# A change to a kernel

A Trainium2 kernel in raw Bass. Each change is traced through the code before it is run; then its result is given, and at the end why.

## The inputs

From the reference program:

~~~python
D_MODEL = 2048
BATCH = 1
SEQ = 256
DEPTH = 1
GRID_W = 64
CTX_LEN = 256
RWKV_HEADS = 16
RWKV_HEAD_DIM = 64
RWKV_WIDTH = RWKV_HEADS * RWKV_HEAD_DIM
DECAY_LORA = 96
ICL_LORA = 96
GATE_LORA = 64
RWKV_GN_EPS = 64e-5
GLA_HEADS = 4
GLA_KEY_DIM = 128
GLA_VAL_DIM = 256
GLA_QK_WIDTH = GLA_HEADS * GLA_KEY_DIM
GLA_V_WIDTH = GLA_HEADS * GLA_VAL_DIM
GLA_GATE_LORA = 16
GLA_TAU = 16.0
GLA_CHUNK = 64
GLA_NORM_EPS = 1e-5
D_FF_RAW = -(-8 * D_MODEL // 3)
D_FF = -(-D_FF_RAW // 256) * 256
NORM_EPS = 1e-6
RWKV_SPLITS = (RWKV_WIDTH, RWKV_WIDTH, RWKV_WIDTH, DECAY_LORA, DECAY_LORA, ICL_LORA, ICL_LORA, GATE_LORA)
GLA_SPLITS = (GLA_QK_WIDTH, GLA_QK_WIDTH, GLA_V_WIDTH, GLA_V_WIDTH, GLA_GATE_LORA, GLA_GATE_LORA)
RWKV_IN = sum(RWKV_SPLITS)
MIX_IN = RWKV_IN + sum(GLA_SPLITS)
N_IN = MIX_IN + 2 * D_MODEL
kernel_name = 'hybrid_rwkv7_gla_gated_dit_block'
~~~

The reference program's inputs, by name, type and shape:

~~~text
x: float32 [1, 256, 2048]
c: float32 [1, 2048]
ctx: float32 [1, 256, 2048]
c_ctx: float32 [2048]
ada_w: float32 [1, 2048, 12288]
ada_b: float32 [1, 12288]
norm_pre_mix: float32 [1, 2048]
norm_post_mix: float32 [1, 2048]
norm_pre_ffn: float32 [1, 2048]
norm_post_ffn: float32 [1, 2048]
w_in: float32 [1, 2048, 10720]
shift_mu: float32 [1, 3520]
rwkv_w0: float32 [1, 2, 1024]
rwkv_w2: float32 [1, 2, 96, 1024]
rwkv_a0: float32 [1, 2, 1024]
rwkv_a2: float32 [1, 2, 96, 1024]
rwkv_g2: float32 [1, 64, 1024]
rwkv_k_k: float32 [1, 1024]
rwkv_k_a: float32 [1, 1024]
rwkv_r_k: float32 [1, 16, 64]
rwkv_ln_g: float32 [1, 1024]
rwkv_ln_b: float32 [1, 1024]
w_rwkv_up: float32 [1, 1024, 2048]
gla_alpha_up: float32 [1, 2, 16, 512]
gla_alpha_b: float32 [1, 2, 512]
gla_norm_g: float32 [1, 1024]
w_gla_up: float32 [1, 1024, 2048]
w_out: float32 [1, 2048, 2048]
ffn_w_gate: float32 [1, 2048, 5632]
ffn_w_up: float32 [1, 2048, 5632]
ffn_w_down: float32 [1, 5632, 2048]
~~~

## The kernel

This version passes the check below. Parts that the changes do not touch are left out, as marked.

~~~python
import math
from contextlib import ExitStack
import concourse.bass as bass
from concourse import mybir
D = 2048
SEQ = 256
CTX = 256
GRID_W = 64
GRID_H = SEQ // GRID_W
RH, RD = 16, 64
RW = RH * RD
LORA = 96
GLORA = 64
GH, GK, GV = 4, 128, 256
GQW, GVW = GH * GK, GH * GV
GLR = 16
FF = 5632
P = 128
# ... lines 19 to 23 left out
C = 64
# ... lines 25 to 51 left out
KH = 8
# ... lines 53 to 91 left out
    def alloc(stack, name, shape, dt=f32):
        return stack.enter_context(nc.sbuf_tensor(name, shape, dt))
# ... lines 94 to 166 left out
        def halves(t, n):
            return t // 2 + n if isinstance(t, int) else t.i * (t.per // 2) + (t.const // 2 + n)
# ... lines 169 to 217 left out
def phase_inputs(nc, A, env):
    alloc, psum, sem, Ring, col = (env[k] for k in ("alloc", "psum", "sem", "Ring", "col"))
# ... lines 220 to 232 left out
    for name, rows in PARAM_ROWS:
# ... lines 234 to 239 left out
        q, at = COL[name], 0
# ... lines 241 to 270 left out
    CW = 512
# ... lines 272 to 278 left out
        xt = alloc(st, "xt", [P, 2, D])
# ... lines 280 to 286 left out
        rows = alloc(st, "ada_rows", [4, 2, CW])
# ... lines 288 to 347 left out
                def turn(n):
                    pe.wait_ge(s_xt[n % 2], 16 * (n // 2 + 1))
                    for g in range(4):
                        b = 4 * n + g
                        if b >= 2:
                            pe.wait_ge(s_fm, b - 1)
                        for f in range(4):
                            last = pe.transpose(p_xT[b % 2][:, f * P:(f + 1) * P],
                                                xt[:, n % 2, (4 * g + f) * P:(4 * g + f + 1) * P], ident[:])
                        last.then_inc(s_xT, 1)
# ... lines 358 to 515 left out
    alloc, psum, sem, Ring = (env[k] for k in ("alloc", "psum", "sem", "Ring"))
# ... lines 517 to 530 left out
        low = alloc(st, "p_low", [P, 2, SEQ])
# ... lines 532 to 690 left out
LATE_STEPS = {0: [(1, 0, 0, cg) for cg in range(2)],
# ... lines 692 to 700 left out
        alloc, sem = env["alloc"], env["sem"]
# ... lines 702 to 720 left out
    def load(self, eng, seg, i, lo, hi, back=0):
# ... lines 722 to 742 left out
        nc, alloc = env["nc"], env["alloc"]
# ... lines 744 to 748 left out
        alloc, sem = env["alloc"], env["sem"]
        self.first, self.tiles, self.banks = first, tiles, banks
# ... lines 751 to 760 left out
        at = MIX_IN + P * (self.first + t)
# ... lines 762 to 788 left out
def phase_rwkv_pre(nc, A, out, env):
    alloc, psum, sem, col, px = (env[k] for k in ("alloc", "psum", "sem", "col", "px"))
# ... lines 791 to 815 left out
    with ExitStack() as st:
# ... lines 817 to 846 left out
        with nc.Block() as block:
# ... lines 848 to 935 left out
            def _(act):
# ... lines 937 to 955 left out
                def gate(j):
# ... lines 957 to 959 left out
                    act.activation(post[:, j % 2, 1, :], pgate, ACT.Copy).then_inc(s_post, 1)
# ... lines 961 to 1076 left out
def phase_rwkv_scan(nc, A, out, env):
    alloc, psum, sem = (env[k] for k in ("alloc", "psum", "sem"))
    shared_d, r_d, dir_d, y_d = (env[k] for k in ("shared_d", "r_d", "dir_d", "y_d"))
    U8 = PAIRS
    GROW = 5
    names = {}
    def sm(name, d):
        if (name, d) not in names:
# ... lines 1085 to 1094 stand in the diff
        kkv = pair_of("kkv", [2, U8, C])
        rc = pair_of("rc", [U8, C])
        ldr = pair_of("ldr", [3, U8, C])
        b = pair_of("b", [U8, C])
# ... lines 1099 to 1164 stand in the diff
                    step[name](*at, *which)
            go("prepare", c, d)
            go("grow", lev, 1 - d, 0)
            go("stage", lev, 1 - d, 1)
            go("rhs", last, d)
            go("prepare1", c, d)
            go("grow", lev, 1 - d, 1)
            go("stage", lev, 1 - d, 2)
            go("u", last, d)
# ... lines 1174 to 1184 stand in the diff
            go("close", lev, 1 - d)
            go("open", c, d)
            go("tokens", c, d)
            go("flips", c, d)
            go("inverse", lev, 1 - d)
        def run(step):
            def body(c, before, x, bx):
                last = None if before is None else (before, bx)
                half(step, 0, last, (c, x), last)
                half(step, 1, last, (c, x), (c, x))
            eng = step["engine"]
            body(0, None, False, False)
            body(1, 0, False, False)
            with eng.Fori(2, 4) as i:
                body(i, i - 1, False, False)
            body(4, 3, True, False)
            body(5, 4, True, True)
            with eng.Fori(6, 8) as i:
# ... lines 1203 to 1224 stand in the diff
                        sp.dma_start(ldr[d][:].rearrange("p a u t -> p (a u) t"), dir_d[d, :, :, bass.ds(at, C)])\
                          .then_inc(sm("in", d), 16)
                        if x:
                            if later_x(c, x):
                                sp.wait_ge(sm("q2", d), c - 4)
                            sp.dma_start(rc[d][:], r_d[:, :, bass.ds(rat, C)]).then_inc(sm("rin", d), 16)
# ... lines 1231 to 1236 left out
                sp.wait_ge(sm("ysum", 0), 8)
                sp.dma_start(y_d, y_sum[:]).then_inc(sm("stored", 0), 16)
                sp.wait_ge(sm("stored", 0), 16)
            @block.vector
            def _(dve):
                dve.memset(keep[:], 1.0).then_inc(sm("init", 0), 1)
# ... lines 1243 to 1260 stand in the diff
                    if later(c):
                        dve.wait_ge(sm("e2", d), c)
                    dve.tensor_tensor_scan(out=flat(b[d])[:, rev], data0=keep[:],
                                           data1=ldr[d][:, 0].rearrange("p u c -> p (u c)")[:, rev], initial=0.0,
                                           op0=ALU.mult, op1=ALU.add).then_inc(sm("b", d), 1)
                    dve.wait_ge(sm("b", d), c + 1)
# ... lines 1267 to 1287 stand in the diff
                            dve.wait_ge(sm("y", d), c - 4)
                        dve.wait_ge(sm("rin", d), c * 16 - 48)
                        dve.wait_ge(sm("e2", d), c + 1)
                        dve.tensor_tensor(q12[d][:, :, 1, :], rc[d][:], b[d][:], ALU.mult).then_inc(sm("q2", d), 1)
                    if later(c):
                        dve.wait_ge(sm("level", d), c * GROW)
# ... lines 1294 to 1319 stand in the diff
                    if later(c):
                        dve.wait_ge(sm("step", d), c * GROW)
# ... lines 1322 to 1361 stand in the diff
                    if later(c):
# ... lines 1363 to 1390 stand in the diff
                    act.wait_ge(sm("b_end", d), c + 1)
                    act.activation(e_end[d][:].unsqueeze(2), b_end[d][:].unsqueeze(2), ACT.Exp)\
# ... lines 1393 to 1557 stand in the diff
def phase_gla(nc, A, out, env):
    alloc, psum, sem, col, px = (env[k] for k in ("alloc", "psum", "sem", "col", "px"))
    ident, ones, yb_d = (env[k] for k in ("ident", "ones", "yb_d"))
    BT = SEQ // P
# ... lines 1562 to 1579 left out
    with ExitStack() as st:
# ... lines 1581 to 1590 left out
        vt = alloc(st, "g_vt", [P, 2 * BT, GVW])
# ... lines 1592 to 1597 left out
        S = [alloc(st, f"g_S{d}", [P, GH, GV]) for d in range(2)]
# ... lines 1599 to 1612 left out
        with nc.Block() as block:
            @block.sync
            def _(sp):
# ... lines 1616 to 1619 left out
                def rows(t0, n, lo):
                    return px[t0:t0 + n, :, lo:].rearrange("f p t -> p f t")
                sp.dma_start(kr[:], rows(T_GK, GH, 0)).then_inc(s_k, 16)
                sp.dma_start(vr[:], rows(T_GV, VT, 0)).then_inc(s_v, 16)
                gates.load(sp, 0)
                gates.load(sp, 1)
                sp.dma_start(qr[:], rows(T_GQ, GH, CTX)).then_inc(s_q, 16)
                sp.dma_start(gm[:], A["gla_masks"]).then_inc(s_mask, 16)
                sp.dma_start(gr[:], rows(T_GG, VT, CTX)).then_inc(s_g, 16)
# ... lines 1629 to 1652 left out
            def _(act):
# ... lines 1654 to 1680 left out
                for n in range(2 * VT * BT // 4):
                    act.wait_ge(s_vt, n + 1)
                    blk, f = n // 2, 4 * (n % 2)
                    act.activation(vt[:, blk, f * P:(f + 4) * P], pl[n % 4][:], ACT.Copy).then_inc(s_vtc, 1)
# ... lines 1685 to 1698 left out
                for n, (l, d) in enumerate(ORDER):
# ... lines 1700 to 1704 left out
                    if l == LEVELS - 1:
                        act.wait_ge(s_att, n + 1)
                        src, dst = (0, 1) if d == 0 else (1, 0)
                        act.activation(att[:, :, src, dst, :], pl[2 * (n % 2)][:].rearrange("p (h t) -> p h t", h=GH),
                                       ACT.Copy).then_inc(s_sel2, 1)
# ... lines 1710 to 1724 left out
            def _(dve):
                step = [0]
# ... lines 1727 to 1766 left out
                def diff(n):
# ... lines 1768 to 1774 left out
                    earlier, later = (1, 0) if d else (0, 1)
# ... lines 1776 to 1819 left out
            def _(pe):
# ... lines 1821 to 1835 left out
                for n in range(2 * VT * BT // 4):
# ... lines 1837 to 1844 left out
                    for f in range(4):
                        src = vr[:, f0 + f, blk * P:(blk + 1) * P] if blk < BT else vp[:, f0 + f, (blk - BT) * P:(blk - BT + 1) * P]
# ... lines 1847 to 1871 left out
                def level(n, kk, qq, cross):
                    if n >= 2:
                        pe.wait_ge(s_sel, 2 * min(n - 1, 2 * (LEVELS - 1)))
                    if n >= 2 * (LEVELS - 1) + 2:
                        pe.wait_ge(s_sel2, 1)
                    blocks = ([(0, 1), (1, 0)][cross[1]],) if cross else ((0, 0), (1, 1))
                    for i, (sb, tb) in enumerate(blocks):
                        for h in range(GH):
                            last = pe.matmul(pl[2 * (n % 2) + i][:, h * P:(h + 1) * P], kk[:, h, sb * P:(sb + 1) * P],
                                             qq[:, h, tb * P:(tb + 1) * P], start=True, stop=True)
                    last.then_inc(s_att, 1)
# ... lines 1883 to 1912 left out
    alloc, psum, sem, col = (env[k] for k in ("alloc", "psum", "sem", "col"))
# ... lines 1914 to 1997 left out
    alloc, psum, sem, Ring, px = (env[k] for k in ("alloc", "psum", "sem", "Ring", "px"))
# ... lines 1999 to 2008 left out
        low = alloc(st, "m_low", [P, 2, 2, 2, SEQ])
# ... lines 2010 to 2107 left out
        alloc, psum, sem = (env[k] for k in ("alloc", "psum", "sem"))
# ... lines 2109 to 2138 left out
def phase_w_out(nc, A, out, env, m, h2, slots, raw):
    alloc, psum, sem, Ring, col = (env[k] for k in ("alloc", "psum", "sem", "Ring", "col"))
# ... lines 2141 to 2148 left out
    with ExitStack() as st:
# ... lines 2150 to 2156 left out
        with nc.Block() as block:
# ... lines 2158 to 2203 left out
            def _(dve):
                step = [0]
# ... lines 2206 to 2237 left out
                def low(k):
# ... lines 2239 to 2267 left out
def phase_ffn_up(nc, A, out, env, h2, hid, raw):
    alloc, psum, sem, Ring = (env[k] for k in ("alloc", "psum", "sem", "Ring"))
# ... lines 2270 to 2274 left out
    with ExitStack() as st:
# ... lines 2276 to 2281 left out
        with nc.Block() as block:
# ... lines 2283 to 2292 left out
            def _(act):
# ... lines 2294 to 2301 left out
                def body(i):
                    for g in range(2):
                        first = isinstance(i, int) and i == 0 and g == 0
# ... lines 2305 to 2314 left out
            def _(dve):
# ... lines 2316 to 2332 left out
                def low(n, at):
# ... lines 2334 to 2336 left out
                def body(i):
                    for g in range(2):
                        first = isinstance(i, int) and i == 0 and g == 0
# ... lines 2340 to 2370 left out
def phase_ffn_down(nc, A, out, env, hid, slots, raw):
    alloc, psum, sem, Ring = (env[k] for k in ("alloc", "psum", "sem", "Ring"))
# ... lines 2373 to 2375 left out
    KQ, CW = 4, 512
    PER = FF // P // KQ
    N = D // CW * PER
    with ExitStack() as st:
        ring = Ring(st, "d", raw, T_MERGE + T_OUT + T_UP, parts=(slots, None))
        yo = alloc(st, "yo", [P, KT, SEQ])
        low = alloc(st, "d_low", [P, 2, SEQ])
        pp = [[psum(st, f"pd_{g}{f}", 512) for f in range(4)] for g in range(2)]
        with nc.Block() as block:
# ... lines 2385 to 2401 left out
            def _(dve):
                def copy(g):
                    dve.wait_ge(ring.used, PER * (g + 1))
                    for f in range(4):
                        if g or f >= 2:
                            dve.wait_ge(s_evac, 4 * g + f - 1)
                        dve.tensor_copy(low[:, f % 2], pp[g % 2][f][:, SEQ:]).then_inc(s_low, 1)
# ... lines 2409 to 2432 left out
def phase_final(nc, A, out, env):
    alloc, psum, sem, col = (env[k] for k in ("alloc", "psum", "sem", "col"))
# ... lines 2435 to 2439 left out
    with ExitStack() as st:
# ... lines 2441 to 2448 left out
        with nc.Block() as block:
# ... lines 2450 to 2461 left out
            def _(act):
# ... lines 2463 to 2466 left out
                for n in range(2 * NQ):
                    q, b = n // 2, n % 2
                    act.wait_ge(s_t, n + 1)
                    act.activation(tok[:, b, q * 512:(q + 1) * 512], pt[n % 2][:], ACT.Copy).then_inc(s_tc, 1)
# ... lines 2471 to 2501 left out
    alloc, end_phase = env["alloc"], env["end_phase"]
# ... lines 2503 to 2526 left out
def scan_masks():
# ... lines 2528 to 2530 left out
    def joins(src, dst, l, back):
        src_half, dst_half = (1, 0) if back else (0, 1)
        return (src >> l + 1 == dst >> l + 1) & (src >> l & 1 == src_half) & (dst >> l & 1 == dst_half)
    for d in range(2):
        m[:, d, 0] = i > t if d else i < t
        m[:, d, 1] = i >= t if d else i <= t
# ... lines 2537 to 2548 stand in the diff
    m = np.zeros((P, 2, 7, P), np.float32)
    for d in range(2):
# ... lines 2551 to 2564 left out
    arrays, A = {}, {}
# ... lines 2566 to 2568 left out
        A[name] = nc.dram_tensor(f"in_{name}", a.shape, mybir.dt.from_np(a.dtype), kind="ExternalInput").ap()
    for name, a in consts().items():
        arrays[name] = a
        A[name] = nc.dram_tensor(name, a.shape, f32, kind="ExternalInput").ap()
# ... lines 2573 to 2576 left out
~~~

## The check

Each version is built for the chip and then run in the instruction-level simulator with its race detector on. The run must end, and the outputs must be finite and agree with the reference within bounds. A version can fail by a data race, a semaphore race, a deadlock, NaN or inf, wrong values, a read of memory that it has not written, or a refusal by the build. The simulator fills memory that was never written with NaN and refuses most reads of bytes that still belong to an earlier tile. The race detector takes semaphore waits and drains, with what follows from them, as order. Queue order serves between TensorE's matmuls and transposes, except in the row-tile case below; on another engine it does not order a compute instruction's write after an earlier compute instruction's read, whatever the distance. It also counts as data races, when nothing orders them, two engines on one PSUM bank and 32-partition quadrant, reads included; two matmuls from different row tiles of one tiling mode into one bank and quadrant; and two Pool instructions in which different Q7 cores both read or both write the same 16 partitions, the cores being counted from each operand's start partition. A wait on an engine's compute instruction covers its earlier compute instructions. Most reads of SBUF or PSUM bytes last written under another tensor's name are refused, padding included.

## Change 1, to the kernel above

~~~diff
--- before.py
+++ after.py
@@ -1085,10 +1085,9 @@
             names[name, d] = sem(f"s_{name}_{'fb'[d]}")
         return names[name, d]
     with ExitStack() as st:
-        masks = alloc(st, "masks", [P, 2, 3, C])
+        masks = alloc(st, "masks", [P, 2, 3 + GROW, C])
+        half_eye = alloc(st, "half_eye", [P, U8, C])
         y_sum = alloc(st, "y_sum", [P, U8, SEQ])
-        masks_bd = alloc(st, "masks_bd", [P, 2, GROW + 1, 2, C])
-        half_eye = alloc(st, "half_eye", [P, P])
         eye = env["ident"]
         def pair_of(name, shape, dt=f32):
             return [alloc(st, f"{name}_{x}", [P] + shape, dt) for x in "fb"]
@@ -1099,66 +1098,57 @@
         bm = pair_of("bm", [U8, C])
         es = pair_of("es", [U8, C])
         q12 = pair_of("q12", [U8, 2, C])
-        q1_bd = pair_of("q1_bd", [U8, 2, C])
-        s1_bd = pair_of("s1_bd", [U8, 2, C])
-        s2_bd = pair_of("s2_bd", [U8, 2, C])
-        v_bd = pair_of("v_bd", [U8, 2, C])
-        u_bd = pair_of("u_bd", [U8, 2, C])
         first = pair_of("first", [U8, C])
         grown = pair_of("grown", [U8, C])
         turned = pair_of("turned", [U8, C])
-        step_bd = pair_of("step_bd", [U8, 2, C])
-        last_bd = pair_of("last_bd", [U8, 2, C])
-        cross_bd = pair_of("cross_bd", [U8, 2, C])
-        t2_bd = pair_of("t2_bd", [U8, 2, C])
+        step = pair_of("step", [U8, C])
+        cross = pair_of("cross", [U8, C])
+        xt = pair_of("xt", [U8, C])
+        t2 = pair_of("t2", [U8, C])
         r1 = pair_of("r1", [U8, C])
         r2 = pair_of("r2", [U8, C])
-        xt_bd = pair_of("xt_bd", [U8, 2, C])
         rhs = pair_of("rhs", [U8, C])
         vt = pair_of("vt", [U8, C])
-        vt_bd = pair_of("vt_bd", [U8, P])
-        s1t_bd = pair_of("s1t_bd", [U8, P])
-        s2t_bd = pair_of("s2t_bd", [U8, P])
+        s1t = pair_of("s1t", [U8, C])
+        s2t = pair_of("s2t", [U8, C])
         u = pair_of("u", [U8, C])
         S = pair_of("S", [U8, C])
-        s_bd = pair_of("s_bd", [U8, 2, C])
         e_end = pair_of("e_end", [U8])
         b_end = pair_of("b_end", [U8])
         keep = alloc(st, "keep", [P, U8 * C])
         refs = alloc(st, "refs", [P, 2])
         pa = [psum(st, f"pa{d}", 2 * U8 * C) for d in range(2)]
         pb = [psum(st, f"pb{d}", 2 * U8 * C) for d in range(2)]
-        W = U8 * C
-        def halves(bd, h):
-            return bd[64 * h:64 * h + 64, :, h, :]
+        BANK = 512
+        STRICT, INCL, LOWER, LEVEL = range(4)
+        HEAD = [slice(0, C), slice(C, P)]
         def flat(t):
             return t[:].rearrange("p u c -> p (u c)")
+        def quads(t):
+            return t.rearrange("p (b u) c -> p b u c", b=2)
+        def over_units(t):
+            return t.unsqueeze(1).unsqueeze(1).broadcast_to([P, 2, U8 // 2, C])
         def mask(n, d):
-            return masks[:, d, n, :].unsqueeze(1).broadcast_to([P, U8, C])
-        def mask_bd(n, d):
-            return masks_bd[:, d, n].unsqueeze(1).broadcast_to([P, U8, 2, C])
-        def twice(t):
-            return t.unsqueeze(2).broadcast_to([P, U8, 2, C])
-        def mask_half(n, d, h):
-            return masks[64 * h:64 * h + 64, d, n, :].unsqueeze(1).broadcast_to([64, U8, C])
-        STRICT, INCL, LOWER = range(3)
-        HEADS = GROW
-        def wide(t):
-            return t[:].rearrange("p u h c -> p u (h c)")
-        def bank(p, n):
-            return p[:, n * W:(n + 1) * W].rearrange("p (u c) -> p u c", u=U8)
+            return over_units(masks[:, d, n, :])
+        def narrow(p, part=0):
+            at = part * (BANK // 2)
+            return p[:].rearrange("p (b x) -> p b x", b=2)[:, :, at:at + BANK // 2].rearrange("p b (u c) -> p b u c", c=C)
+        def paired(p, part):
+            return p[:].rearrange("p (b u q c) -> p b u q c", b=2, q=2, c=C)[:, :, :, part, :]
+        def place(p, j, h, part=0):
+            at = (j // 4) * BANK + part * (BANK // 2) + (j % 4) * C
+            return p[HEAD[h], at:at + C]
+        def place_pair(p, j, h, n):
+            at = (j // 4) * BANK + (j % 4) * 2 * C
+            return p[HEAD[h], at:at + n * C]
         def level(d, l):
-            return bank(pb[d], l % 2)
-        def both(p):
-            return p[:].rearrange("p (u c) -> p u c", u=U8)
+            return (pb if l % 2 else pa)[d]
         def whole(c, n):
             return isinstance(c, int) and c == n
         def later(c):
             return not whole(c, 0)
         def later_x(c, x):
             return x and not whole(c, 4)
-        def needs_bd(c, x):
-            return whole(c, 3) or (x and not whole(c, 7))
         def half(step, d, last, c, lev):
             def go(name, at, *which):
                 if at and name in step:
@@ -1174,11 +1164,11 @@
             go("prepare2", c, d)
             go("grow", lev, 1 - d, 2)
             go("stage", lev, 1 - d, 3)
+            go("output", last, d)
             go("state", last, d)
             go("prepare3", c, d)
             go("grow", lev, 1 - d, 3)
             go("stage", lev, 1 - d, 4)
-            go("output", last, d)
             go("scores1", c, d)
             go("scores2", c, d)
             go("grow", lev, 1 - d, 4)
@@ -1203,22 +1193,17 @@
                 body(i, i - 1, True, True)
             half(step, 0, (7, True), None, (7, True))
             half(step, 1, (7, True), None, None)
-        CLEARED = 8
-        def clear(eng, d):
-            for t in (s1_bd, q1_bd, v_bd, u_bd, t2_bd, last_bd, S, s_bd):
-                eng.memset(t[d][:], 0.0).then_inc(sm("init", 1), 1)
         with nc.Block() as block:
             @block.sync
             def _(sp):
                 sp.dma_start(masks[:], A["scan_masks"]).then_inc(sm("masks", 0), 16)
-                sp.dma_start(masks_bd[:], A["scan_masks_bd"]).then_inc(sm("masks", 0), 16)
                 def body(c, x):
                     for d in range(2):
                         at = c * C if d == 0 else (c * -C) + (11 if x else 3) * C
                         if x:
                             rat = (c * C) - 4 * C if d == 0 else (c * -C) + 7 * C
                         if later(c):
-                            for n, count in (("v_bd", c * 2), ("s1_bd", c * 2), ("n", c), ("q1", c), ("s2_bd", c), ("bm", c)):
+                            for n, count in (("q1", c), ("bm", c), ("s2tr", c)):
                                 sp.wait_ge(sm(n, d), count)
                         sp.dma_start(kkv[d][:].rearrange("p a u t -> p (a u) t"), shared_d[:, :, bass.ds(at, C)])\
                           .then_inc(sm("in", d), 16)
@@ -1243,18 +1228,14 @@
                 dve.wait_ge(sm("init", 0), 1)
                 dve.memset(keep[:].rearrange("p (u c) -> p u c", u=U8)[:, :, 0:1], 0.0).then_inc(sm("init", 0), 1)
                 for n, v in ((0, REF), (1, -REF)):
-                    dve.memset(refs[:, n:n + 1], v)
-                dve.tensor_scalar(half_eye[:], eye[:], 0.5, None, ALU.mult).then_inc(sm("init", 0), 1)
-                clear(dve, 0)
-                for d in range(2):
-                    dve.tensor_copy(wide(cross_bd[d]), eye[:].unsqueeze(1).broadcast_to([P, U8, P]))\
-                       .then_inc(sm("init", 0), 1)
-                    for h in range(2):
-                        at = slice(64 * h, 64 * h + 64)
-                        dve.tensor_copy(first[d][at], eye[at, at].unsqueeze(1).broadcast_to([64, U8, C]))\
-                           .then_inc(sm("init", 0), 1)
-                dve.wait_ge(sm("init", 0), 9)
-                dve.wait_ge(sm("init", 1), 2 * CLEARED + 1)
+                    dve.memset(refs[:, n:n + 1], v).then_inc(sm("init", 0), 1)
+                for h in range(2):
+                    own = eye[HEAD[h], HEAD[h]]
+                    dve.tensor_scalar(half_eye[HEAD[h]], own.unsqueeze(1).broadcast_to([C, U8, C]), 0.5, None, ALU.mult).then_inc(sm("init", 0), 1)
+                    for t in cross + first:
+                        dve.tensor_copy(t[HEAD[h]], own.unsqueeze(1).broadcast_to([C, U8, C])).then_inc(sm("init", 0), 1)
+                dve.wait_ge(sm("init", 0), 14)
+                dve.wait_ge(sm("cleared", 0), 3)
                 def prepare(c, x, d):
                     rev = slice(None, None, -1 if d else 1)
                     dve.wait_ge(sm("in", d), c * 32 + 32)
@@ -1267,21 +1248,21 @@
                     dve.tensor_tensor(bm[d][:], b[d][:], ldr[d][:, 0], ALU.subtract).then_inc(sm("bm", d), 1)
                 def prepare1(c, x, d):
                     dve.wait_ge(sm("es", d), c + 1)
+                    dve.tensor_tensor(ldr[d][:, 1:3], ldr[d][:, 1:3], es[d][:].unsqueeze(1).broadcast_to([P, 2, U8, C]),
+                                      ALU.mult).then_inc(sm("s12", d), 1)
+                    dve.wait_ge(sm("e1", d), c + 1)
                     if later(c):
-                        dve.wait_ge(sm("t2r2", d), c)
-                        dve.wait_ge(sm("q1_bd", d), c * 2)
-                    dve.tensor_tensor(ldr[d][:, 1], ldr[d][:, 1], es[d][:], ALU.mult).then_inc(sm("s1", d), 1)
-                    dve.wait_ge(sm("e1", d), c + 1)
+                        dve.wait_ge(sm("rhs", d), c)
                     dve.tensor_tensor(q12[d][:, :, 0, :], kkv[d][:, 0], bm[d][:], ALU.mult).then_inc(sm("q1", d), 1)
                 def turn(c, d, l, src):
                     dve.transpose(turned[d][:], src).then_inc(sm("turned", d), 1)
                     dve.wait_ge(sm("turned", d), c * GROW + (l + 1))
-                    dve.tensor_tensor(step_bd[d][:], twice(turned[d][:]), mask_bd(l, d), ALU.mult)\
+                    dve.tensor_tensor(quads(step[d][:]), quads(turned[d][:]), mask(LEVEL + l, d), ALU.mult)\
                        .then_inc(sm("step", d), 1)
                 def stage(c, x, d, l):
+                    dve.wait_ge(sm("step", d), c * GROW + l)
                     dve.wait_ge(sm("level", d), c * GROW + l)
-                    dve.wait_ge(sm("step", d), c * GROW + l)
-                    turn(c, d, l, level(d, l - 1))
+                    turn(c, d, l, narrow(level(d, l - 1)))
                 def scores1(c, x, d):
                     if x:
                         if later_x(c, x):
@@ -1294,26 +1275,28 @@
                     dve.wait_ge(sm("n", d), c + 1)
                     dve.sem_inc(sm("n_seen", d), 1)
                     if whole(c, 0):
-                        dve.wait_ge(sm("masks", 0), 32)
-                    dve.copy_predicated(first[d][:], mask(LOWER, d).bitcast(mybir.dt.uint32), bank(pa[d], 0)).then_inc(sm("first", d), 1)
+                        dve.wait_ge(sm("masks", 0), 16)
+                    dve.copy_predicated(quads(first[d][:]), mask(LOWER, d).bitcast(mybir.dt.uint32), narrow(pb[d]))\
+                       .then_inc(sm("first", d), 1)
                 def scores2(c, x, d):
-                    p2 = pb[d][:].rearrange("p (u q c) -> p u q c", u=U8, q=2)
+                    if x:
+                        dve.wait_ge(sm("r1s", d), c - 3)
+                        dve.tensor_tensor(quads(r1[d][:]), narrow(pb[d], 1), mask(INCL, d), ALU.mult)\
+                           .then_inc(sm("r1", d), 1)
                     dve.wait_ge(sm("t2r2", d), c + 1)
-                    for h in range(2):
-                        dve.tensor_tensor(halves(t2_bd[d], h), p2[64 * h:64 * h + 64, :, 0, :],
-                                          mask_half(STRICT, d, h), ALU.mult).then_inc(sm("t2", d), 1)
+                    dve.tensor_tensor(quads(t2[d][:]), paired(pa[d], 0), mask(STRICT, d), ALU.mult)\
+                       .then_inc(sm("t2", d), 1)
                     if x:
-                        dve.tensor_tensor(r2[d][:], p2[:, :, 1, :], mask(INCL, d), ALU.mult).then_inc(sm("r2", d), 1)
-                        dve.wait_ge(sm("r1s", d), c - 3)
-                        dve.tensor_tensor(r1[d][:], bank(pa[d], 1), mask(INCL, d), ALU.mult).then_inc(sm("r1", d), 1)
+                        dve.tensor_tensor(quads(r2[d][:]), paired(pa[d], 1), mask(INCL, d), ALU.mult)\
+                           .then_inc(sm("r2", d), 1)
                 def close(c, x, d):
                     low, high = (32, 0) if d else (0, 32)
-                    dve.wait_ge(sm("last", d), c * 2 + 2)
+                    dve.wait_ge(sm("grown", d), c * GROW + GROW)
                     if later(c):
                         dve.wait_ge(sm("k", d), c)
                     for h in range(2):
-                        dve.transpose(cross_bd[d][64 * h + low:64 * h + low + 32, :, h, high:high + 32],
-                                      last_bd[d][64 * h + high:64 * h + high + 32, :, h, low:low + 32])\
+                        dve.transpose(cross[d][64 * h + low:64 * h + low + 32, :, high:high + 32],
+                                      grown[d][64 * h + high:64 * h + high + 32, :, low:low + 32])\
                            .then_inc(sm("cross", d), 1)
                 def open_(c, x, d):
                     dve.wait_ge(sm("first", d), c + 1)
@@ -1322,40 +1305,36 @@
                     turn(c, d, 0, first[d][:])
                 def inverse(c, x, d):
                     dve.wait_ge(sm("k", d), c + 1)
-                    dve.scalar_tensor_tensor(out=wide(xt_bd[d]), in0=both(pa[d]), scalar=0.5,
-                                             in1=half_eye[:].unsqueeze(1).broadcast_to([P, U8, P]),
-                                             op0=ALU.mult, op1=ALU.add).then_inc(sm("inverse", d), 1)
+                    dve.scalar_tensor_tensor(out=quads(xt[d][:]), in0=narrow(pa[d]), scalar=0.5,
+                                             in1=quads(half_eye[:]), op0=ALU.mult, op1=ALU.add)\
+                       .then_inc(sm("inverse", d), 1)
                 def state(c, x, d):
                     if whole(c, 7):
                         return
                     dve.wait_ge(sm("st", d), c + 1)
-                    dve.tensor_tensor(S[d][:], S[d][:], bank(pa[d], 1), ALU.add).then_inc(sm("sadd", d), 1)
+                    dve.tensor_tensor(quads(S[d][:]), quads(S[d][:]), narrow(pa[d], 1), ALU.add).then_inc(sm("sadd", d), 1)
                     dve.wait_ge(sm("sadd", d), c + 1)
                     dve.wait_ge(sm("e_end", d), c + 1)
                     dve.tensor_tensor(S[d][:], S[d][:], e_end[d][:].unsqueeze(2).broadcast_to([P, U8, C]), ALU.mult)\
                        .then_inc(sm("S", d), 1)
                 def output(c, x, d):
-                    if x:
-                        yat = y_sum[:, :, bass.ds((c * C) - 4 * C if d == 0 else (c * -C) + 7 * C, C)]
-                        dve.wait_ge(sm("y", d), c - 3)
-                        if d or later_x(c, x):
-                            dve.wait_ge(sm("ysum", 0), c * 2 - 8 + d)
-                        dve.tensor_tensor(yat, yat, bank(pb[d], 0), ALU.add).then_inc(sm("ysum", 0), 1)
-                    if needs_bd(c, x):
-                        dve.wait_ge(sm("S", d), c + 1)
-                        for h in range(2):
-                            dve.tensor_copy(halves(s_bd[d], h), S[d][64 * h:64 * h + 64]).then_inc(sm("s_bd", d), 1)
+                    if not x:
+                        return
+                    yat = y_sum[:, :, bass.ds((c * C) - 4 * C if d == 0 else (c * -C) + 7 * C, C)]
+                    dve.wait_ge(sm("y", d), c - 3)
+                    if d or later_x(c, x):
+                        dve.wait_ge(sm("ysum", 0), c * 2 - 8 + d)
+                    dve.tensor_tensor(quads(yat), quads(yat), narrow(pb[d]), ALU.add).then_inc(sm("ysum", 0), 1)
                 run(dict(engine=dve, prepare=prepare, prepare1=prepare1, stage=stage, scores1=scores1, scores2=scores2,
                          close=close, open=open_, inverse=inverse, state=state, output=output))
             @block.scalar
             def _(act):
-                act.wait_ge(sm("init", 1), 2 * CLEARED + 1)
+                act.wait_ge(sm("init", 0), 14)
                 def prepare(c, x, d):
                     last = 0 if d else C - 1
                     act.wait_ge(sm("b", d), c + 1)
                     if later(c):
-                        act.wait_ge(sm("s1", d), c)
-                        act.wait_ge(sm("s2_bd", d), c)
+                        act.wait_ge(sm("s12", d), c)
                     act.activation(es[d][:], b[d][:], ACT.Exp, bias=refs[:, 1:2], scale=-1.0).then_inc(sm("es", d), 1)
                     act.wait_ge(sm("bm", d), c + 1)
                     act.activation(bm[d][:], bm[d][:], ACT.Exp, bias=refs[:, 0:1]).then_inc(sm("e1", d), 1)
@@ -1363,28 +1342,10 @@
                         act.wait_ge(sm("e_end", d), c)
                     act.activation(b_end[d][:].unsqueeze(2), b[d][:, :, last:last + 1], ACT.Copy)\
                        .then_inc(sm("b_end", d), 1)
-                def prepare1(c, x, d):
-                    act.wait_ge(sm("s1", d), c + 1)
-                    if later(c):
-                        act.wait_ge(sm("s1tr", d), c)
-                    for h in range(2):
-                        act.activation(halves(s1_bd[d], h), ldr[d][64 * h:64 * h + 64, 1], ACT.Copy)\
-                           .then_inc(sm("s1_bd", d), 1)
                 def prepare2(c, x, d):
-                    act.wait_ge(sm("q1", d), c + 1)
-                    if later(c):
-                        act.wait_ge(sm("rhs", d), c)
-                    for h in range(2):
-                        act.activation(halves(q1_bd[d], h), q12[d][64 * h:64 * h + 64, :, 0, :], ACT.Copy)\
-                           .then_inc(sm("q1_bd", d), 1)
                     act.wait_ge(sm("es", d), c + 1)
                     act.wait_ge(sm("b_end", d), c + 1)
                     act.activation(b[d][:], b[d][:], ACT.Exp, bias=refs[:, 0:1]).then_inc(sm("e2", d), 1)
-                    if later(c):
-                        act.wait_ge(sm("vtr", d), c)
-                    for h in range(2):
-                        act.activation(halves(v_bd[d], h), kkv[d][64 * h:64 * h + 64, 1], ACT.Copy)\
-                           .then_inc(sm("v_bd", d), 1)
                 def prepare3(c, x, d):
                     if later(c):
                         act.wait_ge(sm("S", d), c)
@@ -1393,165 +1354,158 @@
                        .then_inc(sm("e_end", d), 1)
                 def tokens(c, x, d):
                     act.wait_ge(sm("vtr", d), c + 1)
-                    act.activation(vt_bd[d][:], both(pa[d]), ACT.Copy).then_inc(sm("vt_bd", d), 1)
-                    for h in range(2):
-                        act.activation(vt[d][64 * h:64 * h + 64], both(pa[d])[64 * h:64 * h + 64, :, 64 * h:64 * h + 64],
-                                       ACT.Copy).then_inc(sm("vt", d), 1)
+                    act.activation(quads(vt[d][:]), narrow(pb[d]), ACT.Copy).then_inc(sm("vt", d), 1)
                 def flips(c, x, d):
                     act.wait_ge(sm("s1tr", d), c + 1)
-                    act.activation(s1t_bd[d][:], both(pb[d]), ACT.Copy).then_inc(sm("s1t", d), 1)
+                    act.activation(quads(s1t[d][:]), narrow(pa[d]), ACT.Copy).then_inc(sm("s1t", d), 1)
                     act.wait_ge(sm("s2tr", d), c + 1)
-                    act.activation(s2t_bd[d][:], both(pa[d]), ACT.Copy).then_inc(sm("s2t", d), 1)
+                    act.activation(quads(s2t[d][:]), narrow(pb[d]), ACT.Copy).then_inc(sm("s2t", d), 1)
                 def stage(c, x, d, l):
                     act.wait_ge(sm("turned", d), c * GROW + (l + 1))
-                    act.activation(grown[d][:], level(d, l - 1), ACT.Copy).then_inc(sm("grown", d), 1)
+                    act.activation(quads(grown[d][:]), narrow(level(d, l - 1)), ACT.Copy).then_inc(sm("grown", d), 1)
                 def close(c, x, d):
                     act.wait_ge(sm("level", d), c * GROW + GROW)
-                    if later(c):
-                        act.wait_ge(sm("k", d), c)
-                        act.wait_ge(sm("cross", d), c * 2)
-                    for h in range(2):
-                        act.activation(halves(last_bd[d], h), level(d, GROW - 1)[64 * h:64 * h + 64], ACT.Copy)\
-                           .then_inc(sm("last", d), 1)
+                    act.activation(quads(grown[d][:]), narrow(level(d, GROW - 1)), ACT.Copy).then_inc(sm("grown", d), 1)
                 def rhs_copy(c, x, d):
                     act.wait_ge(sm("rhs", d), c + 1)
-                    act.activation(rhs[d][:], bank(pb[d], 1), ACT.Copy).then_inc(sm("rhsc", d), 1)
+                    act.activation(quads(rhs[d][:]), narrow(pb[d]), ACT.Copy).then_inc(sm("rhsc", d), 1)
                 def u_step(c, x, d):
                     act.wait_ge(sm("u", d), c + 1)
-                    act.activation(u[d][:], bank(pa[d], 0), ACT.Copy).then_inc(sm("uc", d), 1)
-                    if x:
-                        for h in range(2):
-                            act.activation(halves(u_bd[d], h), bank(pa[d], 0)[64 * h:64 * h + 64], ACT.Copy)\
-                               .then_inc(sm("u_bd", d), 1)
-                run(dict(engine=act, prepare=prepare, prepare1=prepare1, prepare2=prepare2, prepare3=prepare3,
+                    act.activation(quads(u[d][:]), narrow(pa[d]), ACT.Copy).then_inc(sm("uc", d), 1)
+                run(dict(engine=act, prepare=prepare, prepare2=prepare2, prepare3=prepare3,
                          tokens=tokens, flips=flips, stage=stage, close=close, rhs=rhs_copy, u=u_step))
             @block.gpsimd
             def _(pool):
-                clear(pool, 1)
-                pool.memset(y_sum[:], 0.0).then_inc(sm("init", 1), 1)
-                pool.wait_ge(sm("masks", 0), 32)
-                def prepare(c, x, d):
-                    pool.wait_ge(sm("es", d), c + 1)
-                    pool.tensor_tensor(ldr[d][:, 2], ldr[d][:, 2], es[d][:], ALU.mult).then_inc(sm("s2", d), 1)
-                    pool.wait_ge(sm("s2", d), c + 1)
-                    if later(c):
-                        pool.wait_ge(sm("s2tr", d), c)
-                    pool.tensor_tensor(s2_bd[d][:], twice(ldr[d][:, 2]), mask_bd(HEADS, d), ALU.mult).then_inc(sm("s2_bd", d), 1)
-                run(dict(engine=pool, prepare=prepare))
+                for t in S:
+                    pool.memset(t[:], 0.0).then_inc(sm("cleared", 0), 1)
+                pool.memset(y_sum[:], 0.0).then_inc(sm("cleared", 0), 1)
             @block.tensor
             def _(pe):
-                pe.wait_ge(sm("init", 1), 2 * CLEARED + 1)
-                def unit(t, d, j):
-                    return t[d][:, j].rearrange("p h c -> p (h c)")
+                pe.wait_ge(sm("init", 0), 14)
+                pe.wait_ge(sm("cleared", 0), 3)
+                UNITS = [(j, h) for i in range(U8) for j, h in ((i, 0), ((i + U8 // 2) % U8, 1))]
+                def of(t, j, h):
+                    return t[HEAD[h], j, :]
                 def scores1(c, x, d):
-                    pe.wait_ge(sm("q1_bd", d), c * 2 + 2)
-                    pe.wait_ge(sm("s1", d), c + 1)
+                    pe.wait_ge(sm("q1", d), c + 1)
+                    pe.wait_ge(sm("s12", d), c + 1)
                     if later(c):
-                        pe.wait_ge(sm("uc", d), c)
+                        pe.wait_ge(sm("rhsc", d), c)
                     if later_x(c, x):
-                        pe.wait_ge(sm("u_bd", d), c * 2 - 8)
-                    for j in range(U8):
-                        last = pe.matmul(pa[d][:, j * C:(j + 1) * C], unit(q1_bd, d, j), ldr[d][:, 1, j, :],
+                        pe.wait_ge(sm("ysum", 0), c * 2 - 9 + d)
+                    pe.sem_inc(sm("n_open", d), 1)
+                    for j, h in UNITS:
+                        last = pe.matmul(place(pb[d], j, h), of(q12[d][:, :, 0, :], j, h), of(ldr[d][:, 1], j, h),
                                          start=True, stop=True)
                     last.then_inc(sm("n", d), 1)
                 def scores2(c, x, d):
                     n = 2 if x else 1
-                    pe.wait_ge(sm("s2_bd", d), c + 1)
-                    pe.wait_ge(sm("q1", d), c + 1)
                     if x:
                         pe.wait_ge(sm("q2", d), c - 3)
+                        pe.sem_inc(sm("r1_open", d), 1)
+                        for j, h in UNITS:
+                            last = pe.matmul(place(pb[d], j, h, 1), of(ldr[d][:, 1], j, h), of(q12[d][:, :, 1, :], j, h),
+                                             start=True, stop=True)
+                        last.then_inc(sm("r1s", d), 1)
                     if later(c):
-                        pe.wait_ge(sm("rhsc", d), c)
-                    if later_x(c, x):
-                        pe.wait_ge(sm("ysum", 0), c * 2 - 9 + d)
-                    for j in range(U8):
-                        last = pe.matmul(pb[d][:, j * P:j * P + n * C], unit(s2_bd, d, j),
-                                         q12[d][:, j, 0:n, :].rearrange("p q c -> p (q c)"), start=True, stop=True)
+                        pe.wait_ge(sm("sadd", d), c)
+                        pe.sem_inc(sm("t2r2_open", d), 1)
+                    for j, h in UNITS:
+                        last = pe.matmul(place_pair(pa[d], j, h, n), of(ldr[d][:, 2], j, h),
+                                         q12[d][HEAD[h], j, 0:n, :].rearrange("p q c -> p (q c)"), start=True, stop=True)
                     last.then_inc(sm("t2r2", d), 1)
-                    if x:
-                        pe.wait_ge(sm("s1_bd", d), c * 2 + 2)
-                        pe.wait_ge(sm("sadd", d), c)
-                        for j in range(U8):
-                            last = pe.matmul(pa[d][:, W + j * C:W + (j + 1) * C], unit(s1_bd, d, j),
-                                             q12[d][:, j, 1, :], start=True, stop=True)
-                        last.then_inc(sm("r1s", d), 1)
+                def turn_all(p, t, d):
+                    for j, h in UNITS:
+                        last = pe.matmul(place(p[d], j, h), of(t, j, h), eye[HEAD[h], HEAD[h]], start=True, stop=True)
+                    return last
                 def tokens(c, x, d):
-                    pe.wait_ge(sm("v_bd", d), c * 2 + 2)
+                    pe.wait_ge(sm("in", d), c * 32 + 32)
                     pe.wait_ge(sm("first", d), c + 1)
                     if x:
                         pe.wait_ge(sm("r1", d), c - 3)
-                    for j in range(U8):
-                        last = pe.transpose(pa[d][:, j * P:(j + 1) * P], unit(v_bd, d, j), eye[:])
-                    last.then_inc(sm("vtr", d), 1)
+                    pe.sem_inc(sm("v_open", d), 1)
+                    turn_all(pb, kkv[d][:, 1], d).then_inc(sm("vtr", d), 1)
                 def flips(c, x, d):
-                    pe.wait_ge(sm("s1_bd", d), c * 2 + 2)
-                    pe.wait_ge(sm("t2", d), c * 2 + 2)
+                    pe.wait_ge(sm("t2", d), c + 1)
                     if x:
                         pe.wait_ge(sm("r2", d), c - 3)
-                    for j in range(U8):
-                        last = pe.transpose(pb[d][:, j * P:(j + 1) * P], unit(s1_bd, d, j), eye[:])
-                    last.then_inc(sm("s1tr", d), 1)
-                    pe.wait_ge(sm("vt_bd", d), c + 1)
-                    pe.wait_ge(sm("vt", d), c * 2 + 2)
-                    for j in range(U8):
-                        last = pe.transpose(pa[d][:, j * P:(j + 1) * P], unit(s2_bd, d, j), eye[:])
-                    last.then_inc(sm("s2tr", d), 1)
+                    pe.sem_inc(sm("s1t_open", d), 1)
+                    turn_all(pa, ldr[d][:, 1], d).then_inc(sm("s1tr", d), 1)
+                    pe.wait_ge(sm("vt", d), c + 1)
+                    pe.sem_inc(sm("s2t_open", d), 1)
+                    turn_all(pb, ldr[d][:, 2], d).then_inc(sm("s2tr", d), 1)
                 def grow(c, x, d, l):
                     pe.wait_ge(sm("step", d), c * GROW + (l + 1))
                     if l:
-                        pe.wait_ge(sm("grown", d), c * (GROW - 1) + l)
-                    else:
+                        pe.wait_ge(sm("grown", d), c * GROW + l)
+                    if l == 0:
                         pe.wait_ge(sm("s1t", d), c + 1)
+                    if l == 1:
+                        pe.wait_ge(sm("s2t", d), c + 1)
+                    pe.sem_inc(sm("level_open", d), 1)
                     src = grown if l else first
-                    for j in range(U8):
-                        last = pe.matmul(level(d, l)[:, j, :], unit(step_bd, d, j), src[d][:, j, :],
+                    for j, h in UNITS:
+                        last = pe.matmul(place(level(d, l), j, h), of(step[d], j, h), of(src[d], j, h),
                                          start=True, stop=True)
                     last.then_inc(sm("level", d), 1)
                 def inverse(c, x, d):
-                    pe.wait_ge(sm("last", d), c * 2 + 2)
+                    pe.wait_ge(sm("grown", d), c * GROW + GROW)
                     pe.wait_ge(sm("cross", d), c * 2 + 2)
-                    pe.wait_ge(sm("s2t", d), c + 1)
-                    for j in range(U8):
-                        last = pe.matmul(pa[d][:, j * P:(j + 1) * P], unit(last_bd, d, j), unit(cross_bd, d, j),
+                    pe.sem_inc(sm("k_open", d), 1)
+                    for j, h in UNITS:
+                        last = pe.matmul(place(pa[d], j, h), of(grown[d], j, h), of(cross[d], j, h),
                                          start=True, stop=True)
                     last.then_inc(sm("k", d), 1)
                 def rhs_sum(c, x, d):
-                    pe.wait_ge(sm("q1_bd", d), c * 2 + 2)
+                    pe.wait_ge(sm("t2", d), c + 1)
+                    pe.wait_ge(sm("vt", d), c + 1)
                     if later(c):
                         pe.wait_ge(sm("S", d), c)
-                    for j in range(U8):
-                        o = pb[d][:, W + j * C:W + (j + 1) * C]
-                        pe.matmul(o, unit(q1_bd, d, j), S[d][:, j, :], start=True, stop=False)
-                        last = pe.matmul(o, unit(t2_bd, d, j), vt[d][:, j, :], start=False, stop=True)
+                    pe.sem_inc(sm("rhs_open", d), 1)
+                    for n in range(0, len(UNITS), 2):
+                        two = UNITS[n:n + 2]
+                        for j, h in two:
+                            pe.matmul(place(pb[d], j, h), of(q12[d][:, :, 0, :], j, h), of(S[d], j, h), start=True, stop=False)
+                        for j, h in two:
+                            last = pe.matmul(place(pb[d], j, h), of(t2[d], j, h), of(vt[d], j, h), start=False, stop=True)
                     last.then_inc(sm("rhs", d), 1)
                 def u_step(c, x, d):
                     pe.wait_ge(sm("inverse", d), c + 1)
                     pe.wait_ge(sm("rhsc", d), c + 1)
-                    for j in range(U8):
-                        last = pe.matmul(pa[d][:, j * C:(j + 1) * C], unit(xt_bd, d, j), rhs[d][:, j, :],
-                                         start=True, stop=True)
+                    pe.sem_inc(sm("u_open", d), 1)
+                    for j, h in UNITS:
+                        last = pe.matmul(place(pa[d], j, h), of(xt[d], j, h), of(rhs[d], j, h), start=True, stop=True)
                     last.then_inc(sm("u", d), 1)
+                def output(c, x, d):
+                    if not x:
+                        return
+                    pe.wait_ge(sm("uc", d), c + 1)
+                    pe.wait_ge(sm("r1", d), c - 3)
+                    pe.wait_ge(sm("r2", d), c - 3)
+                    pe.sem_inc(sm("y_open", d), 1)
+                    for n in range(0, len(UNITS), 2):
+                        two = UNITS[n:n + 2]
+                        for j, h in two:
+                            pe.matmul(place(pb[d], j, h), of(S[d], j, h), of(q12[d][:, :, 1, :], j, h), start=True, stop=False)
+                        for j, h in two:
+                            pe.matmul(place(pb[d], j, h), of(vt[d], j, h), of(r2[d], j, h), start=False, stop=False)
+                        for j, h in two:
+                            last = pe.matmul(place(pb[d], j, h), of(u[d], j, h), of(r1[d], j, h), start=False, stop=True)
+                    last.then_inc(sm("y", d), 1)
                 def state(c, x, d):
                     if whole(c, 7):
                         return
                     pe.wait_ge(sm("uc", d), c + 1)
-                    for j in range(U8):
-                        o = pa[d][:, W + j * C:W + (j + 1) * C]
-                        pe.matmul(o, s2t_bd[d][:, j, :], vt[d][:, j, :], start=True, stop=False)
-                        last = pe.matmul(o, s1t_bd[d][:, j, :], u[d][:, j, :], start=False, stop=True)
+                    pe.wait_ge(sm("s1t", d), c + 1)
+                    pe.wait_ge(sm("s2t", d), c + 1)
+                    pe.sem_inc(sm("st_open", d), 1)
+                    for n in range(0, len(UNITS), 2):
+                        two = UNITS[n:n + 2]
+                        for j, h in two:
+                            pe.matmul(place(pa[d], j, h, 1), of(s2t[d], j, h), of(vt[d], j, h), start=True, stop=False)
+                        for j, h in two:
+                            last = pe.matmul(place(pa[d], j, h, 1), of(s1t[d], j, h), of(u[d], j, h), start=False, stop=True)
                     last.then_inc(sm("st", d), 1)
-                def output(c, x, d):
-                    if not x:
-                        return
-                    pe.wait_ge(sm("uc", d), c + 1)
-                    pe.wait_ge(sm("u_bd", d), c * 2 - 6)
-                    pe.wait_ge(sm("s_bd", d), c * 2 - 6)
-                    for j in range(U8):
-                        o = pb[d][:, j * C:(j + 1) * C]
-                        pe.matmul(o, unit(s_bd, d, j), q12[d][:, j, 1, :], start=True, stop=False)
-                        pe.matmul(o, vt_bd[d][:, j, :], r2[d][:, j, :], start=False, stop=False)
-                        last = pe.matmul(o, unit(u_bd, d, j), r1[d][:, j, :], start=False, stop=True)
-                    last.then_inc(sm("y", d), 1)
                 run(dict(engine=pe, scores1=scores1, scores2=scores2, tokens=tokens, flips=flips,
                          grow=grow, inverse=inverse, rhs=rhs_sum, u=u_step, state=state, output=output))
 GLA_COPY = {4: 6, 8: 8, 13: 10}
@@ -2537,12 +2491,7 @@
         m[:, d, 2] = i < t if d else i > t
         for l in range(5):
             m[:, d, 3 + l] = joins(i, t, l, d) | (i == t)
-    bd = np.zeros((P, 2, 6, 2, C), np.float32)
-    for h in range(2):
-        rows = slice(64 * h, 64 * h + 64)
-        bd[rows, :, 0:5, h] = m[rows, :, 3:8]
-        bd[rows, :, 5, h] = 1.0
-    return {"scan_masks": np.ascontiguousarray(m[:, :, 0:3]), "scan_masks_bd": bd}
+    return {"scan_masks": m}
 def gla_masks():
     import numpy as np
     s, t = np.arange(P)[:, None], np.arange(P)[None, :]
~~~

### Trace

1. The diff, in order.
- Allocations: `masks` grows to [P, 2, 8, C]; every `_bd` tile goes; `half_eye`, `step`, `cross`, `xt`, `t2`, `s1t`, `s2t` become 64 wide per unit.
- Views: `narrow`, `paired`, `place`, `place_pair`, `quads`; `level` alternates whole tensors, `pa` for even l and `pb` for odd.
- `half`: `output` now precedes `state`.
- SP: one mask DMA; reload waits are `q1`, `bm`, `s2tr`.
- DVE: new init counts, `s12`, score reads swapped between `pa` and `pb`, `cross` taken from `grown`.
- ACT: the `_bd` copies go; `grown` counts five per chunk.
- Pool: only memsets, semaphore `cleared`.
- PE: all matmuls are per head at `HEAD[h]`; many `_open` increments.
- `scan_masks` returns all of `m`.

2. Init counts. DVE: `keep` 1, its strided memset 2, two `refs` 4, then per head one `half_eye` and four of `cross + first`, so 4 + 2*5 = 14. The waits ask for 14. Pool increments `cleared` for S_f, S_b and `y_sum`: 3, as waited. The off-diagonal 32-blocks of `cross` start as zeros copied from `eye`, and `close` fills one of them. Init closes.

3. Masks. `m[:, d, 3 + l]` for l = 0..4 reaches index 7, and `masks` holds 3 + GROW = 8. `LEVEL` is 3, so `mask(LEVEL + l, d)` picks the plane that `scan_masks_bd` copied before. The only mask DMA adds 16, matching `dve.wait_ge(sm("masks", 0), 16)`.

4. PSUM geometry. `pa[d]` and `pb[d]` each hold 1024 fp32, two banks of 512. `place(p, j, h, part)` gives bank j//4, offset part*256 + (j%4)*64. So part 0 and part 1 both lie in both banks. In the old layout `bank(p, 0)` and `bank(p, 1)` were separate banks. For j = 5, part 1: 512 + 256 + 64 = 832. `place_pair` for j = 5 starts at 640, and `paired` reads b = 1, u = 1, q = 0 there too. The indices agree.

5. Do head 0 and head 1 matmuls collide as row tiles? Head 0 writes partitions 0-63, quadrants 0 and 1; head 1 writes 64-127. Never the same quadrant, whichever bank. In `rhs_sum` a pair such as (0,0),(4,1) opens two groups. The Trainium skill's PSUM page says `first_mm` clears bits in the bank across the quadrants written, so each group's bits survive until its second matmul. The groups in `output` and `state` also finish before the next start in that bank and quadrant.

6. SBUF reloads. SP at chunk c waits `q1` >= c, `bm` >= c, `s2tr` >= c. The last PE reader of `ldr` and of `kkv[:, 1]` is no later than the `s2tr` matmul, and DVE's `s12` precedes `q1`. `es` is rewritten after `s12` >= c. `q12` slot 0 is rewritten after `rhs` >= c; slot 1 after `y` >= c - 4. The scan into `b` waits for `e2` >= c, and `open_` has waited for DVE's own `first`, which covers the earlier `q2` read. No stale overwrite here.

7. Levels. Grow 0 goes to `pa` after `s1t`; grow 1 to `pb` after `s2t`. Grow 2 returns to `pa` after `step` >= 5c + 3 and `grown` >= 5c + 2, which cover the DVE and ACT reads of level 0. ACT's read of a level waits for `turned` >= 5c + l + 1, so the two readers do not meet. `inverse` writes `pa` after `grown` >= 5c + 5, ACT's read of level 4. Ordered.

8. `rhs`, `u`, `output`, `state`. `rhs` writes `pb` once level 3 has been read. `u` writes `pa` after `inverse`. `output` writes `pb` after `uc`, which implies `rhsc`. `state` writes `pa` part 1 after `uc`, so ACT has left those banks. DVE's `sadd` waits for `st`, which PE issues after `output`, so the matmul read of S precedes the in-place add. That order holds.

9. `scores1` on `pb`: PE waits `rhsc` >= c and, for c >= 5, `ysum` >= 2c - 9 + d. At c = 5, d = 0 that is 1, exactly the first output. It then writes `place(pb[d], j, h)`, part 0 in both banks, and increments `n`. DVE waits `n` >= c + 1 and runs `dve.copy_predicated(quads(first[d][:]), ..., narrow(pb[d]))`, reading part 0 of both banks on all partitions.

10. What does PE do meanwhile? In `scores2` with x it has `pe.wait_ge(sm("q2", d), c - 3)`, `pe.sem_inc(sm("r1_open", d), 1)`, then matmuls to `place(pb[d], j, h, 1)`. Does `q2` order these after the DVE read? DVE's `scores1` issues `tensor_tensor(q12[d][:, :, 1, :], ...).then_inc(sm("q2", d), 1)` first and `copy_predicated` afterwards. At c = 4, `q2` reaches 1 before `first` has begun, so the wait for 4 - 3 = 1 says nothing about it.

11. Could another wait close it? `pe.wait_ge(sm("first", d), c + 1)` stands in `tokens`, after `scores2` in PE's stream. `n_seen` is incremented before the copy and no printed line waits for it; `r1_open` is an increment by PE itself. DVE waits for `n` only, never for `r1s`, before the copy. So the `r1s` matmuls (columns 256-511 of each bank) and the copy's read (columns 0-255) share bank and quadrants with no order. The Trainium skill's PSUM page says a TensorE write and a VectorE read of one bank and quadrant collide even at disjoint columns. Old code had `n` in `bank(pa, 0)` and `r1s` in columns from W on, another bank.

12. Chunks 0 to 3 have x False, so `r1s` is absent; the next `pa` write waits for `sadd`. The pair first appears at c = 4, d = 0, and again every later chunk.

13. Remaining: `scores2` puts t2r2 in `pa` after `sadd` >= c, while DVE reads r1 in `pb`; separate banks. `tokens` waits for `first` and `r1`; `flips` for `t2` and `r2`. Transpose in `turn` pairs a [P, 8, 64] output with a [P, 2, 4, 64] input of equal count; whether the builder objects is not shown.

14. Weighing: semaphore counts and values trace correctly, and no wait cycle was found. The unordered pair at chunk 4, PE's `r1s` write against DVE's `first` read in `pb`, exists on every schedule, since no wait links them, and both start right after `n`. The transpose shape is a lesser, open risk. The forecast is a PSUM bank conflict reported as a data race.

Verdict before the run: it fails with a data race (chance of passing: 8 in 100).

### Result

The version failed with a data race.

~~~text
PsumBankConflict: PSUM bank conflict (core 0): PE WRITE(pb0) and the earlier DVE READ(pb0) both use PSUM bank 4, partitions 0-31, and nothing orders them: the earlier instruction is DVE instruction #677 and engine PE is only synchronized with DVE instructions through #676.
Prior Instruction I-6779 : DVE CopyPredicated out=[dt.float32@first_f_set:[[512, 128], [1, 512]]] in=[dt.uint32@masks_set+128:[[1024, 128], [0, 2], [0, 4], [1, 64]], dt.float32@pb0_set:[[1024, 128], [512, 2], [1, 256]]]  update:S[s_first_f]++1
Current Instruction I-9392 :  PE Matmult out=[dt.float32@pb0_set+256:[[1024, 64], [1, 64]]] in=[dt.float32@q12_f_set+64:[[1024, 64], [1, 64]], dt.float32@ldr_f_set+512:[[1536, 64], [1, 64]]] start_tensor_calc=True stop_tensor_calc=True tile_size=(64, 64) tile_position=(0, 0) 
~~~

## Trying a fix

Steps 9 to 11 found this fault. I-6779 is the `copy_predicated` reading `narrow(pb[d])`; I-9392, writing `pb0_set+256`, is the first `r1s` matmul. DVE #676 reached by `q2` precedes copy #677, so PE needs `first` before that matmul.

~~~diff
--- before.py
+++ after.py
@@ -1403,4 +1403,5 @@
                     if x:
                         pe.wait_ge(sm("q2", d), c - 3)
+                        pe.wait_ge(sm("first", d), c + 1)
                         pe.sem_inc(sm("r1_open", d), 1)
                         for j, h in UNITS:
~~~

`first` counts one per chunk and direction, so c + 1 is reached only when chunk c's copy has read `pb`; the `r1s` write then follows it. DVE needs only `n` from PE for that copy, and `n` stands earlier in PE's stream, so no wait cycle forms. `tokens` already uses the same count. The other bank handovers trace as ordered. The remaining risk is a hidden fault in later chunks, such as in `output` or the values, judged small. Chance of passing: 88 in 100.

The patched version passed the check.

The pass confirms that waiting for `first` before the `r1s` matmuls orders the reported pair, at no cost to the narrow layout; the patched version was not run on a chip. It cures the fault, giving up their overlap with the copy and holding the `t2r2` matmuls behind it. Issuing DVE's `q2` multiply after the copy is another place, untested. "DVE needs only `n` from PE" is false: `dve.wait_ge(sm("level", d), c * GROW)` precedes it.

## Why change 1 failed

The deciding rule, in the check's text and in the Trainium skill's PSUM page, is that two engines on one bank and quadrant need order, whatever the columns. Before the change, this pair used separate banks of `pa`, so no wait was needed. By that page a chip raises `PSUM_COLLISION` when the accesses overlap in time, and the reader mostly gets wrong data; a chip is at risk, not run.

The trace in hindsight. The forecast was right, by the reported pair. Steps 10 and 11 decided it, and step 4 supplied the layout that puts both parts in both banks. Step 11's "DVE waits for `n` only" is false as worded, because `scores1` on DVE also waits for `level`, and with x for `rin` and `e2`; none of these orders the chunk's `r1s` matmuls against the copy. Step 12's wait for `sadd` is absent at chunk 0, where `later(c)` is false, and no earlier read of `pa` needs it there. The open doubt in steps 13 and 14 about the transpose in `turn` is settled as far as this check goes: the failing version reached the simulator, and the patched version keeps that line and passes.

To carry over. When a change packs two results that lay in separate PSUM banks into parts of one bank, check that waits order the second result's matmuls against the instruction that reads the first. To put the matmuls after the read, the increment can stand on that instruction or on a later compute instruction of its engine; one issued just before it does not serve.
